# A change to a kernel

A Trainium2 kernel in raw Bass. Each change is traced through the code before it is run; then its result is given, and at the end why.

## The inputs

From the reference program:

~~~python
D_MODEL = 1024
BATCH = 1
SEQ = 1024
DEPTH = 2
N_MIXERS = 3
NORM_EPS = 1e-6
ROPE_THETA = 10000.0
RET_HEADS = 4
RET_QK_DIM = D_MODEL // RET_HEADS
RET_V_DIM = 2 * D_MODEL // RET_HEADS
RET_CHUNK = 128
LRU_WIDTH = -(-(4 * D_MODEL // 3) // 256) * 256
LRU_BLOCKS = 8
LRU_BLOCK_W = LRU_WIDTH // LRU_BLOCKS
LRU_C = 8.0
CONV_WIDTH = 4
SWA_HEAD_DIM = 64
SWA_Q_HEADS = D_MODEL // SWA_HEAD_DIM
SWA_KV_HEADS = 4
SWA_GROUP = SWA_Q_HEADS // SWA_KV_HEADS
SWA_WINDOW = 128
SWA_BLOCK = 128
FFN_HIDDEN = -(-(8 * D_MODEL // 3) // 256) * 256
N_RET = len(range(0, DEPTH, N_MIXERS))
N_LRU = len(range(1, DEPTH, N_MIXERS))
N_SWA = len(range(2, DEPTH, N_MIXERS))
kernel_name = 'hybrid_retention_rglru_swa_sink_decoder'
~~~

The reference program's inputs, by name, type and shape:

~~~text
x: float32 [1, 1024, 1024]
positions: int32 [1, 1024]
mix_norm: float32 [2, 1024]
ffn_norm: float32 [2, 1024]
final_norm: float32 [1024]
ret_w_in: float32 [1, 1024, 6144]
ret_w_out: float32 [1, 2048, 1024]
lru_w_in: float32 [1, 1024, 3072]
lru_conv_w: float32 [1, 4, 1536]
lru_conv_b: float32 [1, 1536]
lru_w_r: float32 [1, 8, 192, 192]
lru_b_r: float32 [1, 8, 192]
lru_w_i: float32 [1, 8, 192, 192]
lru_b_i: float32 [1, 8, 192]
lru_lambda: float32 [1, 1536]
lru_w_out: float32 [1, 1536, 1024]
swa_w_qkv: float32 [0, 1024, 1536]
swa_b_qkv: float32 [0, 1536]
swa_sinks: float32 [0, 16]
swa_w_out: float32 [0, 1024, 1024]
swa_b_out: float32 [0, 1024]
ffn_w_gu: float32 [2, 1024, 5632]
ffn_w_down: float32 [2, 2816, 1024]
~~~

## The kernel

This version passes the check below. Parts that the changes do not touch are left out, as marked.

~~~python
from contextlib import ExitStack
import concourse.bass as bass
from concourse import mybir
from concourse.alu_op_type import AluOpType as ALU
ACT = mybir.ActivationFunctionType
AX_X = mybir.AxisListType.X
F32 = mybir.dt.float32
F32R = mybir.dt.float32r
I32 = mybir.dt.int32
P = 128
D = 1024
S = 1024
KT = D // P
SB = S // P
BANK = 512
EPS = 1e-6
HEADS = 4
DK = D // HEADS
DV = 2 * D // HEADS
LRU = 1536
BLOCK_W = LRU // 8
GT = 3
GROUPS = LRU // (GT * P)
FFN = 2816
CT = 2
CHUNKS = FFN // (CT * P)
RING = 3
# ... lines 28 to 36 left out
NORM_JOBS = 16
JB_NORM = [0]
JB_RET = NORM_JOBS
JB_NORM.append(JB_RET + HEADS * HEAD_JOBS)
JB_FFN = [JB_NORM[1] + NORM_JOBS]
JB_NORM.append(JB_FFN[0] + CHUNKS * CHUNK_JOBS)
JB_LRU = JB_NORM[2] + NORM_JOBS
L_FIRST, L_TURN, L_LAST = 24, 40, 16
# ... lines 45 to 56 stand in the diff
        self.sem, self.base, self.n, self.turn, self.per = sem, 0, 0, None, 0
    def loop(self, turn, per):
        self.turn, self.per, self.start = turn, per, self.n
    def end(self, turns):
        assert self.n - self.start == self.per, (self.n - self.start, self.per)
        self.n = self.start + self.per * turns
        self.turn = None
    def up(self, ins):
        self.n += 1
        ins.then_inc(self.sem, 1)
# ... lines 67 to 69 left out
def build(nc, x, positions, mix_norm, ffn_norm, final_norm, ret_w_in, ret_w_out, lru_w_in, lru_conv_w,
# ... lines 71 to 73 left out
    with ctx:
        def sb(name, cols, dt=F32, stack=ctx):
            return stack.enter_context(nc.sbuf_tensor(name, [P, cols], dt))
        def sem(name):
            return ctx.enter_context(nc.semaphore(name))
        X = sb("residual", SB * D)
        h_hi, h_lo = sb("h_hi", KT * S, F32R), sb("h_lo", KT * S, F32R)
        raw = sb("w_raw", RING * 512)
        w_hi, w_lo = sb("w_hi", RING * 512, F32R), sb("w_lo", RING * 512, F32R)
        T = sb("tmp", 3 * 512)
        R3 = sb("gate_buf", 8 * 512)
        dk = sb("decay_sb", 520)
# ... lines 86 to 92 stand in the diff
        with ExitStack() as one:
            wri_hi, wri_lo = sb("wri_hi", 2304, F32R, one), sb("wri_lo", 2304, F32R, one)
            uc, wri_raw = sb("uc", 3072, F32, one), sb("wri_raw", 1152, F32, one)
        with ExitStack() as one:
            scr = sb("scratch", 9216, F32, one)
        with ExitStack() as one:
            pos = sb("pos", 1024, I32, one)
            turns_i = sb("turns_i", 1024, I32, one)
        b_hi, b_lo = sb("b_hi", SCORE_COLS, F32R), sb("b_lo", SCORE_COLS, F32R)
        assert SCORE_COLS == 4608
        ps = ctx.enter_context(nc.psum_tensor("ps", [P, 8 * BANK], F32))
# ... lines 104 to 109 stand in the diff
            return R3[:, i * 512:(i + n) * 512]
        spare = [xn[:, c:c + 512] for c in (GT * S, GT * S + 512, 4096 + GT * S)]
        r_buf = (t(0), r3(6), dk[:, 0:512], spare[0])
        i_buf = (t(1), spare[1], spare[2])
        s_buf = (r3(7), t(2))
        x_in = [sem(f"x_in{i}") for i in range(SB)]
        vec_in, pos_in, fn_in = sem("vec_in"), sem("pos_in"), sem("fn_in")
        raw_in = [sem(f"raw_in{i}") for i in range(RING)]
        w_rounded, w_ready, w_begun = sem("w_rounded"), sem("w_ready"), sem("w_begun")
# ... lines 119 to 126 stand in the diff
        s_rounded, s_ready = sem("s_rounded"), sem("s_ready")
        g_sig = sem("g_sig")
        v_rounded = sem("v_rounded")
        o_sq, o_var, o_root, o_ready = sem("o_sq"), sem("o_var"), sem("o_root"), sem("o_ready")
        ot_rounded = sem("ot_rounded")
        f_sig, f_rounded, f_ready = sem("f_sig"), sem("f_rounded"), sem("f_ready")
        lam_e, lam_sp = sem("lam_e"), sem("lam_sp")
        wri_in, wri_zero, wri_round, wri_ready = (
            sem("wri_in"), sem("wri_zero"), sem("wri_round"), sem("wri_ready"))
        u_rounded, u_ready = sem("u_rounded"), sem("u_ready")
        gelu_done, gc_ready = sem("gelu_done"), sem("gc_ready")
        r_sig, i_sig, r_tanh, a_exp, t_root = (
            sem("r_sig"), sem("i_sig"), sem("r_tanh"), sem("a_exp"), sem("t_root"))
        l_scan, y_out, y_rounded, y_ready = (
            sem("l_scan"), sem("y_out"), sem("y_rounded"), sem("y_ready"))
        out_ready, out_done = sem("out_ready"), sem("out_done")
# ... lines 143 to 148 stand in the diff
                               (C_CONV, 48, lru_conv_w[0].rearrange("j (k p) -> (j k) p", p=P)),
                               (C_CONVB, 12, lru_conv_b[0].rearrange("(k p) -> k p", p=P)),
                               (C_BR, 12, lru_b_r[0].rearrange("b c -> (b c)").rearrange("(k p) -> k p", p=P)),
                               (C_BI, 12, lru_b_i[0].rearrange("b c -> (b c)").rearrange("(k p) -> k p", p=P)),
                               (C_LAM, 12, lru_lambda[0].rearrange("(k p) -> k p", p=P))):
# ... lines 154 to 161 stand in the diff
                dst = raw[:, slot * 512:(slot + 1) * 512]
                if len(src.shape) == 3:
                    dst = dst.rearrange("p (k n) -> p k n", k=4)
                sp.dma_start(dst, src).then_inc(raw_in[slot], 16)
            def rows(w, kh, col):
# ... lines 167 to 169 left out
            def head(h, first):
                for j in range(HEAD_UNITS):
                    if j < 8:
                        tile, kh = j // 2, j % 2
                        src = rows(ret_w_in[0], kh, (tile // 2) * D + h * DK + (tile % 2) * P)
                    elif j < 24:
                        k = (j - 8) % 8
                        off = (2 * D + HEADS * DV) if j < 16 else 2 * D
                        src = ret_w_in[0][k * P:(k + 1) * P, bass.ds(off + h * DV, DV)]
                    else:
                        nh, k = (j - 24) // 4, (j - 24) % 4
                        src = ret_w_out[0][bass.ds(h * DV + k * P, P), nh * 512:(nh + 1) * 512]
                    load(j % RING, src, None if first and j < RING else
                         last(h * HEAD_UNITS + j, j, not first))
# ... lines 184 to 186 left out
            def ffn(layer):
                def chunk(c, restart):
                    for j in range(CHUNK_UNITS):
                        if j < 8:
                            tile, up, kh = j // 4, (j // 2) % 2, j % 2
                            src = rows(ffn_w_gu[layer], kh, up * FFN + c * (CT * P) + tile * P)
                        else:
                            nh, k = (j - 8) // 2, j % 2
                            src = ffn_w_down[layer][bass.ds(c * (CT * P) + k * P, P), nh * 512:(nh + 1) * 512]
                        load(j % RING, src, last(UB_FFN[layer] + c * CHUNK_UNITS + j, j, restart))
# ... lines 197 to 200 left out
            def gates(g, w, n, behind=None):
                sp.wait_ge(wri_ready, n)
                sp.wait_ge(wri_zero, 1)
# ... lines 204 to 208 left out
                for dst, src in pieces:
                    if behind is not None and dst is pieces[-1][0]:
                        sp.wait_ge(w_ready, behind)
                    sp.dma_start(dst, src).then_inc(wri_in, 16)
            def into(g, gate, u0, waited=False):
                for j in range(6):
                    tile, kh = j // 2, j % 2
                    src = rows(lru_w_in[0], kh, (0 if gate else LRU) + g * (GT * P) + tile * P)
                    load(j % RING, src, None if waited and j == 0 else last(u0 + j, j, False))
# ... lines 218 to 226 left out
            with sp.Fori(1, GROUPS) as g:
                u0 = UB_LRU + g * 18 - 6
                into(g, False, u0)
                gates(g, lru_w_r, 2 * g, last(u0 + 6, 0, False))
                into(g, True, u0 + 6, waited=True)
# ... lines 232 to 235 left out
            sp.wait_ge(psum_free, JB_NORM[3])
            sp.dma_start(scr[:, 0:D], final_norm.rearrange("(a n) -> a n", a=1).to_broadcast([P, D]))\
              .then_inc(fn_in, 16)
            for s in range(SB):
                sp.wait_ge(out_ready, s + 1)
                sp.dma_start(out[0, s * P:(s + 1) * P, :], xn[:, s * D:(s + 1) * D]).then_inc(out_done, 16)
            sp.wait_ge(out_done, 16 * SB)
        @block.gpsimd
        def _(pool):
            nc.gpsimd.memset(ident[:], 0.0).then_inc(ident_ready, 1)
# ... lines 246 to 250 left out
            def split(slot, loads, u, used):
# ... lines 252 to 256 left out
                nc.gpsimd.tensor_copy(w_hi[:, cut], raw[:, cut]).then_inc(w_rounded, 1)
                pool.wait_ge(w_rounded, u + 1)
                nc.gpsimd.tensor_tensor(w_lo[:, cut], raw[:, cut], w_hi[:, cut].bitcast(F32),
                                        ALU.subtract).then_inc(w_ready, 1)
            def head(h, first):
                for j in range(HEAD_UNITS):
                    u, slot = h * HEAD_UNITS + j, j % RING
                    used = None if first and j < RING else u if j < 2 else u - 1
                    split(slot, 16 * (h * (11 if slot < 2 else 10) + j // RING + 1), u, used)
# ... lines 266 to 268 left out
            landed = [HEADS * (11 if slot < 2 else 10) for slot in range(RING)]
            def units(n, u0, before, restart=False):
                for j in range(n):
                    split(j % RING, 16 * (before[j % RING] + j // RING + 1), u0 + j,
                          u0 + j - (0 if restart and j < 2 else 1))
            def ffn(layer, landed):
                def chunk(c, restart):
                    units(CHUNK_UNITS, UB_FFN[layer] + c * CHUNK_UNITS, [c * 4 + n for n in landed], restart)
                chunk(0, layer == 0)
                with pool.Fori(1, CHUNKS) as c:
                    chunk(c, False)
            ffn(0, landed)
            landed = [n + 4 * CHUNKS for n in landed]
            pool.wait_ge(psum_full, JB_LRU)
            nc.gpsimd.memset(wri_raw[:], 0.0).then_inc(wri_zero, 1)
            def gates(g, n, at):
                pool.wait_ge(wri_in, 64 * (n + 1))
                touch(wri_raw[:, 0:1])
                cut = slice(at * 1152, (at + 1) * 1152)
                nc.gpsimd.tensor_copy(wri_hi[:, cut], wri_raw[:]).then_inc(wri_round, 1)
                pool.wait_ge(wri_round, n + 1)
                nc.gpsimd.tensor_tensor(wri_lo[:, cut], wri_raw[:], wri_hi[:, cut].bitcast(F32),
                                        ALU.subtract).then_inc(wri_ready, 1)
            units(6, UB_LRU, landed)
            gates(0, 0, 0)
            units(6, UB_LRU + 6, [n + 2 for n in landed])
            gates(0, 1, 1)
            with pool.Fori(1, GROUPS) as g:
                u0 = UB_LRU + g * 18 - 6
                now = [n + g * 6 - 2 for n in landed]
                units(6, u0, now)
                pool.wait_ge(psum_full, JB_LRU + L_FIRST + (g - 1) * L_TURN + 1)
# ... lines 301 to 307 left out
        def _(pe):
            def free(e):
                pe.wait_ge(psum_free, e - 7)
            def three(o, l_hi, l_lo, r_hi, r_lo, start, stop, begins=False):
                m = nc.tensor.matmul(o, l_hi, r_hi, start=start, stop=False)
                if begins:
                    m.then_inc(w_begun, 1)
                nc.tensor.matmul(o, l_hi, r_lo, start=False, stop=False)
                return nc.tensor.matmul(o, l_lo, r_hi, start=False, stop=stop)
            def rows_unit(j, u, kh, banks):
                pe.wait_ge(w_ready, u + 1)
                for kk in range(4):
                    w = slice((j % RING) * 512 + kk * P, (j % RING) * 512 + (kk + 1) * P)
                    for hf in range(2):
# ... lines 322 to 324 left out
                        if kh == 1 and kk == 3:
                            m.then_inc(psum_full, 1)
            def cols_unit(j, u, k, nk, l_hi, l_lo, at, e0, base, ready=None):
                pe.wait_ge(w_ready, u + 1)
                w = slice((j % RING) * 512, (j % RING + 1) * 512)
                for s in range(SB):
                    if k == 0:
                        free(base + e0 + s)
                    if ready is not None:
                        pe.wait_ge(ready[0], ready[1](s))
                    c = at + s * P
                    m = three(bank(e0 + s), l_hi[:, c:c + P], l_lo[:, c:c + P], w_hi[:, w], w_lo[:, w],
# ... lines 337 to 373 stand in the diff
                    if i == 0:
                        pe.wait_ge(qk_ready, h * 8 + 8)
                    free(base + J_S + i)
                    for d in range(2):
                        kc, qc = (2 + d) * S + c * P, d * S + q
                        m = three(bank(J_S + i, 0, n), a_hi[:, kc:kc + P], a_lo[:, kc:kc + P],
                                  a_hi[:, qc:qc + n], a_lo[:, qc:qc + n], d == 0, d == 1)
                    m.then_inc(psum_full, 1)
                for k in range(KT):
                    cols_unit(16 + k, ub + 16 + k, k, KT, h_hi, h_lo, k * S, J_V, base)
                pe.wait_ge(s_ready, h * 16 + 16)
                for s in range(SB):
                    free(base + J_O + s)
                    pe.wait_ge(psum_free, base + J_V + s + 1)
# ... lines 388 to 393 left out
                    m.then_inc(psum_full, 1)
                for s in range(SB):
                    free(base + J_T + s)
                    pe.wait_ge(o_ready, h * 8 + s + 1)
                    for d in range(4):
                        m = nc.tensor.transpose(bank(J_T + s, d * P, P),
                                                R3[:, s * 512 + d * P:s * 512 + (d + 1) * P], ident[:])
                    m.then_inc(psum_full, 1)
                for nh in range(2):
                    for k in range(4):
# ... lines 404 to 428 stand in the diff
                    for tile in range(GT):
                        for m_i in range(2):
                            e = e0 + (hf * GT + tile) * 2 + m_i
                            free(base + e)
                            if hf == 0 and m_i == 0 and tile < 2:
                                pe.wait_ge(u_ready, 3 * g + 2 + tile)
                            for kt in MEETS[tile]:
                                w = slice(m_i * 1152 + kt * 384 + tile * P, m_i * 1152 + kt * 384 + (tile + 1) * P)
                                r = slice(kt * S + hf * 512, kt * S + (hf + 1) * 512)
                                m = three(bank(e), wri_hi[:, w], wri_lo[:, w], u_hi[:, r], u_lo[:, r],
                                          kt == MEETS[tile][0], kt == MEETS[tile][-1])
                            m.then_inc(psum_full, 1)
            def lru_outof(g, u0, base, e0, nh, y_hi, y_lo):
                for k in range(GT):
                    j = nh * 3 + k
# ... lines 444 to 450 stand in the diff
                base, u0 = JB_LRU + L_FIRST + (g - 1) * L_TURN, UB_LRU + g * 18 - 6
                lru_into(u0, base, 0)
                lru_into(u0 + 6, base, 6)
                for nh in range(2):
                    lru_outof(g - 1, u0 + 12, base, L_OUT + 8 * nh, nh, a_hi, a_lo)
                lru_gates(g, base, L_RI, a_hi, a_lo)
            base, u0 = JB_LRU + L_FIRST + (GROUPS - 2) * L_TURN, UB_LRU + (GROUPS - 1) * 18 - 6
            lru_into(u0, base, 0)
            lru_into(u0 + 6, base, 6)
            lru_outof(GROUPS - 2, u0 + 12, base, L_OUT, 0, a_hi, a_lo)
            lru_gates(GROUPS - 1, base, L_RI_LAST, h_hi, h_lo)
# ... lines 462 to 507 stand in the diff
                nc.scalar.activation(scr[:, (4 + i) * S:(5 + i) * S], scr[:, (2 + i) * S:(3 + i) * S],
                                     ACT.Sin).then_inc(table_out, 1)
                act.wait_ge(table_out, i + 1)
                act.dma_start(rope_dram[i], scr[:, (4 + i) * S:(5 + i) * S]).then_inc(rope_saved, 16)
            act.wait_ge(lam_e, 1)
            nc.scalar.activation(small[:, 12:24], small[:, 0:12], ACT.Exp).then_inc(lam_sp, 1)
            act.wait_ge(rope_saved, 32)
            with act.Fori(0, HEADS) as h:
                base = JB_RET + h * HEAD_JOBS
                act.wait_ge(psum_full, base)
                act.dma_start(R3[:, 0:S], rope_dram[1]).then_inc(rope_in, 16)
                act.dma_start(R3[:, S:2 * S], rope_dram[0]).then_inc(rope_in, 16)
# ... lines 520 to 526 left out
                for s in range(SB):
# ... lines 528 to 530 left out
                    if s >= 3:
                        act.wait_ge(psum_free, base + J_G + s - 2)
                    nc.scalar.activation(t(s % 3), bank(J_G + s), ACT.Sigmoid).then_inc(g_sig, 1)
                for i, (c, q, n) in enumerate(SCORES):
                    act.wait_ge(psum_free, base + J_S + i + 1)
                    nc.scalar.activation(b_hi[:, SCORE_AT[i]:SCORE_AT[i] + n], T[:, (i % 3) * 512:(i % 3) * 512 + n],
                                         ACT.Copy).then_inc(s_rounded, 1)
                for s in range(SB):
                    full(base + J_V + s)
                    nc.scalar.activation(a_hi[:, s * 512:(s + 1) * 512], bank(J_V + s), ACT.Copy)\
                        .then_inc(v_rounded, 1)
                act.wait_ge(s_ready, h * 16 + 16)
                load_sqrt()
                for s in range(SB):
                    full(base + J_O + s)
                    if s >= 3:
                        act.wait_ge(o_sq, h * 8 + s - 2)
# ... lines 548 to 554 stand in the diff
                                         bank(J_T + s).rearrange("p (d n) -> p d n", d=4), ACT.Copy)\
                        .then_inc(ot_rounded, 1)
            def ffn(layer):
                with act.Fori(0, CHUNKS) as c:
                    base, n = JB_FFN[layer] + c * CHUNK_JOBS, (layer * CHUNKS + c) * 4
                    def rounded(i):
                        act.wait_ge(psum_free, base + 2 * i + 2)
                        at = (i // 2) * S + (i % 2) * 512
                        nc.scalar.activation(a_hi[:, at:at + 512], r3(4 + i), ACT.Copy).then_inc(f_rounded, 1)
                    for tile in range(CT):
                        for hf in range(2):
                            i = tile * 2 + hf
                            act.wait_ge(psum_full, base + 4 * tile + hf + 1)
                            nc.scalar.activation(r3(i), bank(4 * tile + 2 * hf), ACT.Sigmoid).then_inc(f_sig, 1)
# ... lines 569 to 580 left out
            def u_round(g, base, u_hi, begun=None, full_to=None):
                for tile in range(GT):
                    if begun is not None and tile < 2:
                        act.wait_ge(w_begun, begun + tile)
                    elif full_to is not None:
                        act.wait_ge(psum_full, full_to)
                    act.wait_ge(psum_free, base + 2 * tile + 2)
                    nc.scalar.activation(u_hi[:, tile * S:(tile + 1) * S], uc[:, tile * S:(tile + 1) * S],
                                         ACT.Copy).then_inc(u_rounded, 1)
            def gate_chain(g, base, e0, y_hi):
                def gates(i):
# ... lines 592 to 595 left out
                    nc.scalar.activation(r_buf[i % 4], bank(e0 + 2 * i), ACT.Sigmoid,
                                         bias=gc_gate[:, 15 + tile:16 + tile]).then_inc(r_sig, 1)
                    full(base + e0 + 2 * i + 1)
                    if i >= 3:
                        act.wait_ge(psum_free, base + e0 + 2 * i - 4)
                    nc.scalar.activation(i_buf[i % 3], bank(e0 + 2 * i + 1), ACT.Sigmoid,
                                         bias=gc_gate[:, 18 + tile:19 + tile]).then_inc(i_sig, 1)
                def tanh_exp(items):
                    for i in items:
# ... lines 605 to 607 left out
                        nc.scalar.activation(s_buf[i % 2], r_buf[i % 4], ACT.Tanh,
                                             scale=gc_gate[:, 21 + i % GT:22 + i % GT]).then_inc(r_tanh, 1)
                    for i in items:
                        act.wait_ge(r_tanh, 6 * g + i + 1)
                        nc.scalar.activation(r_buf[i % 4], r_buf[i % 4], ACT.Exp,
                                             scale=gc_gate[:, i % GT:i % GT + 1]).then_inc(a_exp, 1)
                def roots(items):
                    for i in items:
                        nc.scalar.activation(s_buf[i % 2], s_buf[i % 2], ACT.Sqrt).then_inc(t_root, 1)
                def y_round(items):
                    for i in items:
                        act.wait_ge(y_out, 6 * g + i + 1)
                        act.wait_ge(psum_full, base + e0 + (6 if i < GT else 12))
# ... lines 621 to 641 left out
            gate_chain(0, JB_LRU, 12, a_hi)
            with act.Fori(1, GROUPS - 1) as g:
                base = JB_LRU + L_FIRST + (g - 1) * L_TURN
                gelu(g, base, 6)
                u_round(g, base, a_hi, UB_LRU + g * 18 - 6 + 12 + GT + 2, base + L_RI)
                gate_chain(g, base, L_RI, a_hi)
            base = JB_LRU + L_FIRST + (GROUPS - 2) * L_TURN
            gelu(GROUPS - 1, base, 6)
            u_round(GROUPS - 1, base, h_hi, None, base + L_OUT)
# ... lines 651 to 664 stand in the diff
            def link(ins):
                step.up(ins)
                dve.wait_ge(dve_step, step.now())
# ... lines 668 to 692 stand in the diff
            dve.wait_ge(pos_in, 32)
            ang, tmp, rs, rc = (scr[:, i * S:(i + 1) * S] for i in (6, 7, 2, 3))
            link(nc.vector.tensor_copy(tmp, pos[:]))
            link(TS(ang, tmp, invf[:], None, ALU.mult))
            parts = (6.28125, 0.00193500518798828125, 3.01991598196e-07)
            for unit in (4096.0, 1.0):
                link(TS(tmp, ang, 1.0 / (6.283185307179586 * unit), None, ALU.mult))
                link(nc.vector.tensor_copy(turns_i[:], tmp))
                link(nc.vector.tensor_copy(tmp, turns_i[:]))
                for part in parts:
                    link(STT(ang, tmp, -part * unit, ang, ALU.mult, ALU.add))
            TS(rs, ang, 3.1415925, -3.1415925, ALU.min, ALU.max).then_inc(table_arg, 1)
            dve.wait_ge(table_arg, 1)
            link(STT(rc, rs, -1.0, rs, ALU.mult, ALU.max))
            TS(rc, rc, -1.0, 1.5707963267948966, ALU.mult, ALU.add).then_inc(table_arg, 1)
            lam = cols[:, C_LAM:C_LAM + 12]
            link(TS(small[:, 24:36], lam, -1.0, None, ALU.mult))
            TT(small[:, 0:12], lam, small[:, 24:36], ALU.min).then_inc(lam_e, 1)
# ... lines 711 to 725 left out
            def add(e, le, s, nh):
                c = slice(s * D + nh * 512, s * D + (nh + 1) * 512)
                full(e)
                TT(X[:, c], bank(le), X[:, c], ALU.add).then_inc(psum_free, 1)
            with dve.Fori(0, HEADS) as h:
# ... lines 731 to 733 left out
                for pair in range(2):
# ... lines 735 to 737 left out
                    dve.wait_ge(psum_full, e + 2)
                    TT(ac[0], bank(b), cs[0], ALU.mult)
                    TT(as_[0], bank(b), sn[0], ALU.mult).then_inc(psum_free, 1)
                    TT(ac[1], bank(b + 2), cs[1], ALU.mult)
                    TT(as_[1], bank(b + 2), sn[1], ALU.mult)
                    dve.wait_ge(psum_full, e + 4)
                    TT(bs[0], bank(b + 1), sn[0], ALU.mult)
                    TT(bc[0], bank(b + 1), cs[0], ALU.mult).then_inc(psum_free, 1)
                    TT(bs[1], bank(b + 3), sn[1], ALU.mult).then_inc(psum_free, 1)
                    dve.wait_ge(psum_free, e + 3)
                    TT(ac[0], ac[0], bs[0], ALU.subtract).then_inc(rope_out, 1)
                    dve.wait_ge(rope_out, n + 1)
                    TT(bc[1], bank(b + 3), cs[1], ALU.mult).then_inc(psum_free, 1)
                    TT(as_[0], bc[0], as_[0], ALU.add).then_inc(rope_out, 1)
                    TT(ac[1], ac[1], bs[1], ALU.subtract).then_inc(rope_out, 1)
                    dve.wait_ge(psum_free, e + 4)
                    TT(as_[1], bc[1], as_[1], ALU.add).then_inc(rope_out, 1)
# ... lines 755 to 761 left out
                for s in range(SB):
                    dve.wait_ge(g_sig, h * 8 + s + 1)
                    i = TT(r3(s), bank(J_G + s), t(s % 3), ALU.mult)
                    i.then_inc(psum_free, 1)
                dve.wait_ge(decay_in, h * 16 + 16)
                for i in range(len(SCORES) + 1):
                    if i < len(SCORES):
# ... lines 769 to 771 left out
                        else:
                            dve.wait_ge(psum_free, base + J_S)
# ... lines 774 to 779 left out
                        k.then_inc(psum_free, 1)
                    if i:
                        n, a = SCORES[i - 1][2], SCORE_AT[i - 1]
                        dve.wait_ge(s_rounded, h * 16 + i)
                        TT(b_lo[:, a:a + n], T[:, ((i - 1) % 3) * 512:((i - 1) % 3) * 512 + n],
                           b_hi[:, a:a + n].bitcast(F32), ALU.subtract).then_inc(s_ready, 1)
                for s in range(SB):
                    dve.wait_ge(v_rounded, h * 8 + s + 1)
                    c = slice(s * 512, (s + 1) * 512)
                    i = TT(a_lo[:, c], bank(J_V + s), a_hi[:, c].bitcast(F32), ALU.subtract)
                    i.then_inc(psum_free, 1)
                for s in range(SB):
# ... lines 792 to 798 stand in the diff
                for s in range(SB):
                    TS(r3(s), r3(s), rstd[:, s:s + 1], None, ALU.mult).then_inc(o_ready, 1)
                for s in range(SB):
                    dve.wait_ge(ot_rounded, h * 8 + s + 1)
                    cut = (slice(None), slice(None), slice(s * P, (s + 1) * P))
                    i = TT(b_lo[:, 0:4096].rearrange("p (d n) -> p d n", d=4)[cut],
                           bank(J_T + s).rearrange("p (d n) -> p d n", d=4),
                           b_hi[:, 0:4096].rearrange("p (d n) -> p d n", d=4)[cut].bitcast(F32), ALU.subtract)
                    i.then_inc(psum_free, 1)
# ... lines 808 to 811 left out
            def ffn(layer):
                with dve.Fori(0, CHUNKS) as c:
                    base, n = JB_FFN[layer] + c * CHUNK_JOBS, (layer * CHUNKS + c) * 4
                    for tile in range(CT):
                        for hf in range(2):
# ... lines 817 to 819 left out
                            k.then_inc(psum_free, 1)
                            dve.wait_ge(psum_free, base + 4 * tile + 2 * hf + 1)
                            full(base + 4 * tile + 2 + hf)
                            k = TT(r3(4 + i), r3(4 + i), bank(4 * tile + 2 * hf + 1), ALU.mult)
                            k.then_inc(psum_free, 1)
# ... lines 825 to 839 left out
            def conv(g, base, e0):
                link(take(gc_conv, g))
                for tile in range(GT):
# ... lines 843 to 852 left out
                    i.then_inc(psum_free, 2)
            def gelu_seen(g, e0):
                for tile in range(GT):
                    dve.wait_ge(gelu_done, 3 * g + tile + 1)
                    nc.vector.memset(small[:, 64 + tile:65 + tile], 0.0).then_inc(psum_free, 2)
            def u_split(g, u_hi, u_lo, tiles=range(GT)):
                for tile in tiles:
                    c = slice(tile * S, (tile + 1) * S)
                    dve.wait_ge(u_rounded, 3 * g + tile + 1)
                    TT(u_lo[:, c], uc[:, c], u_hi[:, c].bitcast(F32), ALU.subtract).then_inc(u_ready, 1)
            def gate_chain(g, y_hi, y_lo, meanwhile=None):
                def cut(i):
                    return slice(i % GT * S + i // GT * 512, i % GT * S + i // GT * 512 + 512)
                def gated(items):
                    for i in items:
                        dve.wait_ge(i_sig, 6 * g + i + 1)
                        TT(uc[:, cut(i)], uc[:, cut(i)], i_buf[i % 3], ALU.mult).then_inc(psum_free, 2)
                def scans(items):
                    first = step.now()
# ... lines 872 to 875 left out
                    for j, i in enumerate(items):
                        dve.wait_ge(dve_step, first + j + 1)
                        step.up(TT(uc[:, cut(i)], uc[:, cut(i)], s_buf[i % 2], ALU.mult))
                    for j, i in enumerate(items):
                        dve.wait_ge(dve_step, first + j + 3)
# ... lines 881 to 885 left out
                    for j, i in enumerate(items):
                        dve.wait_ge(l_scan, 6 * g + i + 1)
                        TT(R3[:, cut(i)], uc[:, cut(i)], R3[:, cut(i)], ALU.mult).then_inc(y_out, 1)
# ... lines 889 to 894 left out
                TS(gc_gate[:, 0:3], gc_gate[:, 21:24], -2.0, None, ALU.mult).then_inc(gc_ready, 1)
# ... lines 896 to 929 left out
            for s in range(SB):
                add(base + L_OUT + s, L_OUT + s, s, 0)
            def second_half_out():
                for s in range(SB):
                    add(base + L_RI_LAST + 12 + s, L_RI_LAST + 12 + s, s, 1)
            gate_chain(GROUPS - 1, h_hi, h_lo, second_half_out)
            for nh in range(2):
                for s in range(SB):
                    add(base + L_TURN + nh * 8 + s, nh * 8 + s, s, nh)
            norm(3)
# ... lines 940 to 950 stand in the diff
                    STT(xn[:, s * D:(s + 1) * D], X[:, s * D:(s + 1) * D], rstd[:, s:s + 1], fn,
                        ALU.mult, ALU.mult).then_inc(out_ready, 1)
INS = ["x", "positions", "mix_norm", "ffn_norm", "final_norm", "ret_w_in", "ret_w_out", "lru_w_in",
       "lru_conv_w", "lru_conv_b", "lru_w_r", "lru_b_r", "lru_w_i", "lru_b_i", "lru_lambda", "lru_w_out",
       "ffn_w_gu", "ffn_w_down"]
def constants():
    import numpy as np
    freq = np.float32(10000.0) ** (-np.arange(P, dtype=np.float32) * np.float32(2.0) / np.float32(DK))
    log_gamma = np.log1p(-(2.0 ** (-5.0 - np.arange(HEADS, dtype=np.float64))))
# ... lines 960 to 964 left out
def kernel(**inputs):
# ... lines 966 to 971 left out
    for name, a in {**given, **constants()}.items():
        arrays[f"in_{name}"] = a
        args.append(nc.dram_tensor(f"in_{name}", a.shape, mybir.dt.from_np(a.dtype), kind="ExternalInput").ap())
# ... lines 975 to 978 left out
~~~

## The check

Each version is built for the chip and then run in the instruction-level simulator with its race detector on. The run must end, and the outputs must be finite and agree with the reference within bounds. A version can fail by a data race, a semaphore race, a deadlock, NaN or inf, wrong values, a read of memory that it has not written, or a refusal by the build. The simulator fills memory that was never written with NaN and refuses most reads of bytes that still belong to an earlier tile.

## Change 1, to the kernel above

~~~diff
--- before.py
+++ after.py
@@ -45,12 +45,14 @@
 JB_NORM.append(JB_LRU + L_FIRST + (GROUPS - 1) * L_TURN + L_LAST)
 JB_FFN.append(JB_NORM[3] + NORM_JOBS)
 JOBS = JB_FFN[1] + CHUNKS * CHUNK_JOBS
+JB_NORM.append(JOBS)
 L_OUT, L_RI, L_RI_LAST = 12, 28, 20
 HEAD_UNITS, CHUNK_UNITS = 32, 12
 UB_FFN = [HEADS * HEAD_UNITS]
 UB_LRU = UB_FFN[0] + CHUNKS * CHUNK_UNITS
 UB_FFN.append(UB_LRU + GROUPS * 18)
 UNITS = UB_FFN[1] + CHUNKS * CHUNK_UNITS
+FIRST, FIRST_LRU = (0, 2), (0, 1)
 C_MIX, C_FFN, C_CONV, C_CONVB, C_BR, C_BI, C_LAM = 0, 16, 32, 80, 92, 104, 116
 class Tally:
     def __init__(self, sem):
@@ -86,7 +88,8 @@
         ident = sb("ident", P)
         cols = sb("cols", P)
         gc_conv, gc_gate = sb("gc_conv", 24), sb("gc_gate", 24)
-        ssq, rstd, invf, small = sb("ssq", 8), sb("rstd", 8), sb("invf", 1), sb("small", 72)
+        ssq, rstd, invf, small = sb("ssq", 16), sb("rstd", 8), sb("invf", 1), sb("small", 72)
+        eps = small[:, 70:71]
         with ExitStack() as one:
             xn = sb("xn", SB * D, F32, one)
         a_hi, a_lo = sb("a_hi", 4096, F32R), sb("a_lo", 4096, F32R)
@@ -104,6 +107,9 @@
         rope_dram = nc.dram_tensor("rope_tables", (2, P, S), F32, kind="Internal").ap()
         def bank(e, a=0, n=BANK):
             return ps[:, (e % 8) * BANK + a:(e % 8) * BANK + a + n]
+        def nbank(n, i):
+            b = [b for b in range(8) if b not in (FIRST_LRU if n == 2 else FIRST)][i % 6]
+            return ps[:, b * BANK:(b + 1) * BANK]
         def t(i):
             return T[:, i * 512:(i + 1) * 512]
         def r3(i, n=1):
@@ -119,8 +125,9 @@
         ident_ready, vec_T, cols_ready = sem("ident_ready"), sem("vec_T"), sem("cols_ready")
         psum_full, psum_free = sem("psum_full"), sem("psum_free")
         dve_step, act_step = sem("dve_step"), sem("act_step")
-        n_sq, n_var, n_root, xn_ready, h_rounded = (
-            sem("n_sq"), sem("n_var"), sem("n_root"), sem("xn_ready"), sem("h_rounded"))
+        n_sq, n_sq_dve, n_var, n_root, n_rstd = (
+            sem("n_sq"), sem("n_sq_dve"), sem("n_var"), sem("n_root"), sem("n_rstd"))
+        xn_dve, xn_act, h_rounded = sem("xn_dve"), sem("xn_act"), sem("h_rounded")
         table_arg, table_out, rope_saved = sem("table_arg"), sem("table_out"), sem("rope_saved")
         rope_in, decay_in = sem("rope_in"), sem("decay_in")
         rope_out, qk_rounded, qk_ready = sem("rope_out"), sem("qk_rounded"), sem("qk_ready")
@@ -143,6 +150,8 @@
         block = ctx.enter_context(nc.Block())
         @block.sync
         def _(sp):
+            for s in range(SB):
+                sp.dma_start(X[:, s * D:(s + 1) * D], x[0, s * P:(s + 1) * P, :]).then_inc(x_in[s], 16)
             vec = scr[:, 8 * 1024:8 * 1024 + P]
             for at, n, src in ((C_MIX, 16, mix_norm.rearrange("l (k p) -> (l k) p", p=P)),
                                (C_FFN, 16, ffn_norm.rearrange("l (k p) -> (l k) p", p=P)),
@@ -154,8 +163,6 @@
                 sp.dma_start(vec[at:at + n, :], src).then_inc(vec_in, 16)
             sp.dma_start(pos[:], positions.to_broadcast([P, S])).then_inc(pos_in, 16)
             sp.dma_start(invf[:], inv_freq).then_inc(pos_in, 16)
-            for s in range(SB):
-                sp.dma_start(X[:, s * D:(s + 1) * D], x[0, s * P:(s + 1) * P, :]).then_inc(x_in[s], 16)
             def load(slot, src, ready):
                 if ready is not None:
                     sp.wait_ge(w_ready, ready)
@@ -337,37 +344,57 @@
                               k == 0, k == nk - 1, s == 0)
                     if k == nk - 1:
                         m.then_inc(psum_full, 1)
-            def tile_rows(j, u, base, banks, wait, norm=None):
+            def tile_rows(j, u, base, banks, wait):
                 free(base + wait)
-                if norm is not None:
-                    pe.wait_ge(psum_free, JB_NORM[norm] + 8)
                 rows_unit(j, u, 0, banks)
-                if norm is not None:
-                    pe.wait_ge(psum_free, JB_NORM[norm] + 16)
                 rows_unit(j + 1, u + 1, 1, banks)
-            def norm(n):
-                for k in range(KT):
+            def norm_and_tile(n, u0, banks):
+                e0 = JB_NORM[n]
+                def transposes(k):
                     for hf in range(2):
-                        e = JB_NORM[n] + 2 * k + hf
-                        if e >= 8:
-                            free(e)
+                        i = 2 * k + hf
+                        if n and i == 0:
+                            pe.wait_ge(psum_free, e0)
+                        if i >= 6:
+                            pe.wait_ge(psum_free, e0 + i - 5)
                         for s in range(4):
-                            if k == 0:
-                                pe.wait_ge(xn_ready, 8 * n + hf * 4 + s + 1)
+                            if k in (0, 4):
+                                if hf == 0:
+                                    pe.wait_ge(xn_dve, 8 * n + k + s + 1)
+                                else:
+                                    pe.wait_ge(xn_act, 8 * n + k + s + 1)
                             c = (hf * 4 + s) * D + k * P
-                            m = nc.tensor.transpose(bank(e, s * P, P), xn[:, c:c + P], ident[:])
+                            m = nc.tensor.transpose(nbank(n, i)[:, s * P:(s + 1) * P], xn[:, c:c + P], ident[:])
                         m.then_inc(psum_full, 1)
+                def products(k):
+                    pe.wait_ge(psum_free, e0 + 2 * k + 2)
+                    if k % 4 == 0:
+                        pe.wait_ge(w_ready, u0 + k // 4 + 1)
+                    w = slice(k * P, (k + 1) * P)
+                    for hf in range(2):
+                        r = slice(k * S + hf * 512, k * S + (hf + 1) * 512)
+                        m = three(bank(banks[hf]), w_hi[:, w], w_lo[:, w], h_hi[:, r], h_lo[:, r],
+                                  k == 0, k == KT - 1, k % 4 == 0 and hf == 0)
+                        if k == KT - 1:
+                            m.then_inc(psum_full, 1)
+                for k in range(KT + 2):
+                    if k < KT:
+                        transposes(k)
+                    if k >= 2:
+                        products(k - 2)
             pe.wait_ge(vec_in, 16 * 7)
             pe.wait_ge(ident_ready, 2)
             nc.tensor.transpose(ps[:, 7 * BANK:7 * BANK + P], scr[:, 8 * 1024:8 * 1024 + P],
                                 ident[:]).then_inc(vec_T, 1)
             pe.wait_ge(cols_ready, 1)
-            norm(0)
-            with pe.Fori(0, HEADS) as h:
+            def head(h, first):
                 base, ub = JB_RET + h * HEAD_JOBS, h * HEAD_UNITS
                 for tile in range(4):
                     b = 4 * (tile // 2) + tile % 2
-                    tile_rows(2 * tile, ub + 2 * tile, base, (b, b + 2), b + 2, 0 if tile == 0 else None)
+                    if first and tile == 0:
+                        norm_and_tile(0, ub, FIRST)
+                    else:
+                        tile_rows(2 * tile, ub + 2 * tile, base, (b, b + 2), b + 2)
                 for k in range(KT):
                     cols_unit(8 + k, ub + 8 + k, k, KT, h_hi, h_lo, k * S, J_G, base)
                 for i, (c, q, n) in enumerate(SCORES):
@@ -404,25 +431,35 @@
                         j = 24 + nh * 4 + k
                         cols_unit(j, ub + j, k, 4, b_hi, b_lo, k * S, J_W + nh * 8, base,
                                   (psum_free, lambda s: base + J_T + s + 1) if nh == 0 and k == 0 else None)
+            head(0, True)
+            with pe.Fori(1, HEADS) as h:
+                head(h, False)
             def ffn(layer):
-                with pe.Fori(0, CHUNKS) as c:
+                def chunk(c, first):
                     base, ub = JB_FFN[layer] + c * CHUNK_JOBS, UB_FFN[layer] + c * CHUNK_UNITS
                     for i in range(4):
                         b = 4 * (i // 2) + i % 2
-                        tile_rows(2 * i, ub + 2 * i, base, (b, b + 2), b + 2, 2 * layer + 1 if i == 0 else None)
+                        if first and i == 0:
+                            norm_and_tile(2 * layer + 1, ub, FIRST)
+                        else:
+                            tile_rows(2 * i, ub + 2 * i, base, (b, b + 2), b + 2)
                     for nh in range(2):
                         for k in range(CT):
                             if nh == 0:
                                 pe.wait_ge(f_ready, (layer * CHUNKS + c) * 4 + 2 * k + 2)
                             j = 8 + nh * 2 + k
                             cols_unit(j, ub + j, k, CT, a_hi, a_lo, k * S, 8 + nh * 8, base)
-            norm(1)
+                chunk(0, True)
+                with pe.Fori(1, CHUNKS) as c:
+                    chunk(c, False)
             ffn(0)
-            norm(2)
-            def lru_into(u0, base, e0):
+            def lru_into(u0, base, e0, first=False):
                 for tile in range(GT):
                     e = e0 + 2 * tile
-                    tile_rows(2 * tile, u0 + 2 * tile, base, (e, e + 1), e + 1, 2 if e == 0 else None)
+                    if first and tile == 0:
+                        norm_and_tile(2, u0, FIRST_LRU)
+                    else:
+                        tile_rows(2 * tile, u0 + 2 * tile, base, (e, e + 1), e + 1)
             def lru_gates(g, base, e0, u_hi, u_lo):
                 pe.wait_ge(wri_ready, 2 * g + 2)
                 for hf in range(2):
@@ -444,7 +481,7 @@
                     if nh == 0:
                         pe.wait_ge(y_ready, g * 6 + k + 4)
                     cols_unit(j, u0 + j, k, GT, y_hi, y_lo, k * S, e0, base)
-            lru_into(UB_LRU, JB_LRU, 0)
+            lru_into(UB_LRU, JB_LRU, 0, True)
             lru_into(UB_LRU + 6, JB_LRU, 6)
             lru_gates(0, JB_LRU, 12, a_hi, a_lo)
             with pe.Fori(1, GROUPS - 1) as g:
@@ -462,46 +499,55 @@
             lru_outof(GROUPS - 2, u0 + 12, base, L_RI_LAST + 12, 1, a_hi, a_lo)
             for nh in range(2):
                 lru_outof(GROUPS - 1, u0 + 18, base + L_TURN, 8 * nh, nh, h_hi, h_lo)
-            norm(3)
             ffn(1)
         @block.scalar
         def _(act):
             def full(e):
                 act.wait_ge(psum_full, e + 1)
-            def square_rows(s, n):
-                junk = s % 4 * D
-                nc.scalar.activation(R3[:, junk:junk + D], X[:, s * D:(s + 1) * D], ACT.Square,
-                                     accum_out=ssq[:, s:s + 1]).then_inc(n_sq, 1)
-            def block_ready(n, e, s):
-                act.wait_ge(psum_free, e - 7 + s)
-                if s >= 4:
-                    act.wait_ge(n_sq, 8 * n + s - 3)
+            def square_rows(s, half):
+                c = s * D + half * 512
+                nc.scalar.activation(R3[:, s * 512:(s + 1) * 512], X[:, c:c + 512], ACT.Square,
+                                     accum_out=ssq[:, half * 8 + s:half * 8 + s + 1]).then_inc(n_sq, 1)
             def load_sqrt():
                 nc.scalar.activation(small[:, 71:72], ident[:, 0:1], ACT.Sqrt)
-            def norm(n):
+            def stats(n):
                 if n:
                     load_sqrt()
+                    for s in range(SB):
+                        act.wait_ge(psum_free, JB_NORM[n] - 15 + s)
+                        square_rows(s, 0)
                 for hf in range(2):
                     for s in range(hf * 4, hf * 4 + 4):
                         if n == 0:
                             act.wait_ge(x_in[s], 16)
-                            if s >= 4:
-                                act.wait_ge(n_sq, s - 3)
+                            square_rows(s, 0)
                         else:
-                            block_ready(n, JB_NORM[n], s)
-                        square_rows(s, n)
+                            act.wait_ge(psum_free, JB_NORM[n] - 7 + s)
+                            act.wait_ge(n_sq, 16 * n - 8 + s + 1)
+                            square_rows(s, 1)
                     act.wait_ge(n_var, 2 * n + hf + 1)
                     nc.scalar.activation(rstd[:, hf * 4:hf * 4 + 4], ssq[:, hf * 4:hf * 4 + 4],
-                                         ACT.Sqrt).then_inc(n_root, 1)
+                                         ACT.Sqrt, bias=eps, scale=1.0 / D).then_inc(n_root, 1)
+            def norm(n):
+                stats(n)
+                def scaled(half):
+                    for s in range(4, SB):
+                        c = s * D + half * 512
+                        nc.scalar.activation(xn[:, c:c + 512], X[:, c:c + 512], ACT.Copy,
+                                             scale=rstd[:, s:s + 1]).then_inc(xn_act, 1)
+                act.wait_ge(n_rstd, 2 * n + 2)
+                scaled(0)
                 if n == 0:
                     act.wait_ge(cols_ready, 1)
                 for k in range(KT):
                     for hf in range(2):
-                        e = JB_NORM[n] + 2 * k + hf
-                        full(e)
+                        i = 2 * k + hf
+                        full(JB_NORM[n] + i)
                         g = (C_MIX + (n // 2) * 8 if n % 2 == 0 else C_FFN + (n // 2) * 8) + k
-                        nc.scalar.activation(h_hi[:, k * S + hf * 512:k * S + (hf + 1) * 512], bank(e),
+                        nc.scalar.activation(h_hi[:, k * S + hf * 512:k * S + (hf + 1) * 512], nbank(n, i),
                                              ACT.Copy, scale=cols[:, g:g + 1]).then_inc(h_rounded, 1)
+                    if k == 0:
+                        scaled(1)
             norm(0)
             for i in range(2):
                 act.wait_ge(table_arg, i + 1)
@@ -548,7 +594,7 @@
                     nc.scalar.activation(t(s % 3), bank(J_O + s), ACT.Square,
                                          accum_out=ssq[:, s:s + 1]).then_inc(o_sq, 1)
                 act.wait_ge(o_var, h + 1)
-                nc.scalar.activation(rstd[:], ssq[:], ACT.Sqrt).then_inc(o_root, 1)
+                nc.scalar.activation(rstd[:], ssq[:, 0:SB], ACT.Sqrt).then_inc(o_root, 1)
                 for s in range(SB):
                     full(base + J_T + s)
                     nc.scalar.activation(b_hi[:, 0:4096].rearrange("p (d n) -> p d n", d=4)[:, :, s * P:(s + 1) * P],
@@ -651,14 +697,7 @@
             gate_chain(GROUPS - 1, base, L_RI_LAST, h_hi)
             norm(3)
             ffn(1)
-            load_sqrt()
-            for hf in range(2):
-                for s in range(hf * 4, hf * 4 + 4):
-                    block_ready(4, JOBS, s)
-                    square_rows(s, 4)
-                act.wait_ge(n_var, 8 + hf + 1)
-                nc.scalar.activation(rstd[:, hf * 4:hf * 4 + 4], ssq[:, hf * 4:hf * 4 + 4],
-                                     ACT.Sqrt).then_inc(n_root, 1)
+            stats(4)
         @block.vector
         def _(dve):
             step = Tally(dve_step)
@@ -668,25 +707,40 @@
             def full(e):
                 dve.wait_ge(psum_full, e + 1)
             TT, TS, STT = nc.vector.tensor_tensor, nc.vector.tensor_scalar, nc.vector.scalar_tensor_tensor
+            def inverse_root(n, hf):
+                q = slice(hf * 4, hf * 4 + 4)
+                dve.wait_ge(n_sq, 16 * n + hf * 4 + 4)
+                if n == 0:
+                    dve.wait_ge(n_sq_dve, hf * 4 + 4)
+                TT(ssq[:, q], ssq[:, q], ssq[:, 8 + hf * 4:12 + hf * 4], ALU.add).then_inc(n_var, 1)
+                dve.wait_ge(n_root, 2 * n + hf + 1)
+                nc.vector.reciprocal(rstd[:, q], rstd[:, q]).then_inc(n_rstd, 1)
             def norm(n):
-                for hf in range(2):
-                    q = slice(hf * 4, hf * 4 + 4)
-                    dve.wait_ge(n_sq, 8 * n + hf * 4 + 4)
-                    TS(ssq[:, q], ssq[:, q], 1.0 / D, EPS, ALU.mult, ALU.add).then_inc(n_var, 1)
-                    dve.wait_ge(n_root, 2 * n + hf + 1)
-                    link(nc.vector.reciprocal(rstd[:, q], rstd[:, q]))
-                    for s in range(hf * 4, hf * 4 + 4):
-                        TS(xn[:, s * D:(s + 1) * D], X[:, s * D:(s + 1) * D], rstd[:, s:s + 1], None,
-                           ALU.mult).then_inc(xn_ready, 1)
+                def scaled(half):
+                    for s in range(4):
+                        c = s * D + half * 512
+                        TS(xn[:, c:c + 512], X[:, c:c + 512], rstd[:, s:s + 1], None, ALU.mult)\
+                            .then_inc(xn_dve, 1)
+                inverse_root(n, 0)
+                dve.wait_ge(n_rstd, 2 * n + 1)
+                scaled(0)
+                inverse_root(n, 1)
                 for k in range(KT):
                     for hf in range(2):
-                        e = JB_NORM[n] + 2 * k + hf
+                        i = 2 * k + hf
                         g = (C_MIX + (n // 2) * 8 if n % 2 == 0 else C_FFN + (n // 2) * 8) + k
                         c = slice(k * S + hf * 512, k * S + (hf + 1) * 512)
-                        dve.wait_ge(h_rounded, 16 * n + 2 * k + hf + 1)
-                        i = STT(h_lo[:, c], bank(e), cols[:, g:g + 1], h_hi[:, c].bitcast(F32),
-                                ALU.mult, ALU.subtract)
-                        i.then_inc(psum_free, 1)
+                        dve.wait_ge(h_rounded, 16 * n + i + 1)
+                        STT(h_lo[:, c], nbank(n, i), cols[:, g:g + 1], h_hi[:, c].bitcast(F32),
+                            ALU.mult, ALU.subtract).then_inc(psum_free, 1)
+                    if k == 0:
+                        scaled(1)
+            link(nc.vector.memset(eps, EPS))
+            for s in range(SB):
+                dve.wait_ge(x_in[s], 16)
+                c = s * D + 512
+                STT(scr[:, 2048 + s * 512:2048 + (s + 1) * 512], X[:, c:c + 512], 1.0, X[:, c:c + 512],
+                    ALU.mult, ALU.mult, accum_out=ssq[:, 8 + s:9 + s]).then_inc(n_sq_dve, 1)
             dve.wait_ge(vec_T, 1)
             nc.vector.tensor_copy(cols[:], ps[:, 7 * BANK:7 * BANK + P]).then_inc(cols_ready, 1)
             norm(0)
@@ -792,7 +846,7 @@
                     dve.wait_ge(o_sq, h * 8 + s + 1)
                     i = TT(r3(s), bank(J_O + s), r3(s), ALU.mult)
                     i.then_inc(psum_free, 1)
-                TS(ssq[:], ssq[:], 1.0 / DV, EPS, ALU.mult, ALU.add).then_inc(o_var, 1)
+                TS(ssq[:, 0:SB], ssq[:, 0:SB], 1.0 / DV, EPS, ALU.mult, ALU.add).then_inc(o_var, 1)
                 dve.wait_ge(psum_free, base + J_T)
                 dve.wait_ge(o_root, h + 1)
                 link(nc.vector.reciprocal(rstd[:], rstd[:]))
@@ -940,11 +994,8 @@
             ffn(1)
             fn = scr[:, 0:D]
             for hf in range(2):
-                q = slice(hf * 4, hf * 4 + 4)
-                dve.wait_ge(n_sq, 8 * 4 + hf * 4 + 4)
-                TS(ssq[:, q], ssq[:, q], 1.0 / D, EPS, ALU.mult, ALU.add).then_inc(n_var, 1)
-                dve.wait_ge(n_root, 8 + hf + 1)
-                link(nc.vector.reciprocal(rstd[:, q], rstd[:, q]))
+                inverse_root(4, hf)
+                dve.wait_ge(n_rstd, 8 + hf + 1)
                 if hf == 0:
                     dve.wait_ge(fn_in, 16)
                 for s in range(hf * 4, hf * 4 + 4):
~~~

### Trace

1. The diff, in order.
 - Constants: `JB_NORM` gains `JOBS` as entry 4; `FIRST = (0, 2)` and `FIRST_LRU = (0, 1)` name banks.
 - Buffers: `ssq` grows from 8 to 16 columns; `eps = small[:, 70:71]`; new `nbank(n, i)` picks one of six banks.
 - Semaphores: `n_sq_dve`, `n_rstd`, `xn_dve`, `xn_act` are added and `xn_ready` goes.
 - SP: the X loads move ahead of the vector loads.
 - PE: `norm` and its place in the stream go; `norm_and_tile` interleaves transposes with the first weight tile. Head 0 and chunk 0 are peeled, and `lru_into` takes `first`.
 - ACT: half-row squares, `stats`, `scaled`, Sqrt with bias and scale.
 - DVE: `inverse_root`, half-row scaling of rows 0 to 3, squares of x for norm 0.
 - The final norm uses `stats(4)` and `inverse_root(4, hf)`.
 - No hunk falls in the gpsimd block.

2. Do the `n_sq` counts agree? Norm 0 has 8 ACT squares, so `n_sq` ends at 8. Norm 1 does 8 of half 0 (9 to 16) and 8 of half 1 (17 to 24). `inverse_root` waits `16 * n + hf * 4 + 4`: 4 and 8 for n=0, 20 and 24 for n=1, 68 and 72 for n=4. ACT's own wait `16 * n - 8 + s + 1` is 9 for n=1, s=0, which is half 0 of row 0, the previous writer of that junk slot. For n=0 the second half comes from DVE, and `n_sq_dve` is waited at 4 and 8. The counts match.

3. Does ACT read X too early? The adds free their jobs with nh=0 for all s, then nh=1. Half 0 of row s waits `JB_NORM[n] - 15 + s`, job JB_NORM−16+s freed; half 1 waits `JB_NORM[n] - 7 + s`. `JB_NORM[4]` equals JOBS, so `stats(4)` reads the last chunk's adds. These waits order the reads.

4. Who writes `eps` first? `link(nc.vector.memset(eps, EPS))` is among DVE's first instructions; ACT's Sqrt follows a wait on `n_var`, raised by a later DVE instruction. Among printed lines, `small` is used at 0:36, 64:67 and 71, so column 70 is its own; lines 711 to 725 are left out. The DVE junk occupies `scr` columns 2048 to 6143, clear of `pos` and `turns_i` (0 to 2047) and of `vec` (8192 on). Its reuse as `rs` and `rc` follows the wait for `n_sq_dve` at 8.

5. Could `scaled` write `xn` over `a_hi`/`a_lo` while PE still reads them? DVE reaches `norm(n)` after its sixteen adds, each behind `full(e)`, and ACT's `scaled(0)` waits `n_rstd` at 2n+2, raised by DVE after those. PE's reads are over.

6. PSUM banks. For FIRST, `nbank` cycles 1, 3, 4, 5, 6, 7. Transpose i=6 returns to bank 1 and waits `psum_free` e0+1, meaning i=0 freed; i=15 waits e0+10, freeing i=9. Products accumulate in banks 0 and 2, disjoint from the six. By the Trainium skill's PSUM page, a `first_mm` clears only its own bank's bits on the written quadrants, so the interleaved transposes do not touch the open groups. `products(7)` waits e0+16, so tile 1's banks 1 and 3 are free afterwards. For n=0, bank 7 is first used at i=5, after PE's `cols_ready` wait. No bank conflict appears.

7. Does `psum_full` keep its order? PE raises sixteen for transposes; `products(7)` comes after `transposes(7)` and raises two, hf 0 then hf 1. ACT's `full(JB_NORM[n] + i)` thus names the right transpose. Units also match: `w = slice(k * P, (k + 1) * P)` covers slot 0 for k 0 to 3 and slot 1 for k 4 to 7.

8. Can the interleaving wait on something that needs later transposes? PE issues `transposes(0)`, `transposes(1)`, `transposes(2)`, then `products(0)`, and only then `transposes(3)`. At `products(0)` PE waits `psum_free` e0+2 and, since k % 4 == 0, `pe.wait_ge(w_ready, u0 + k // 4 + 1)`, i.e. `w_ready` at u0+1. By then `psum_full` has risen by 6 from e0.
 - Norm 0: u0 = 0; Pool's first split in `head` carries `used = None`, and none of the printed Pool lines before it waits on `psum_full` (lines 246 to 250 and 252 to 256 are left out).
 - The half-1 scaling: `transposes(4)` needs `xn_dve` and `xn_act` past 8n+4, given after the k=0 evacuations. It does not need a product.
 - Norm 1: the printed `ffn(0, landed)` goes directly to `units`, with no printed wait on the norm's transposes.

9. Norm 2 is different. The Pool stream reads, in order:
 `ffn(0, landed)`, `pool.wait_ge(psum_full, JB_LRU)`, `nc.gpsimd.memset(wri_raw[:], 0.0)`, then after the definition of `gates`, `units(6, UB_LRU, landed)`.
 `JB_LRU = JB_NORM[2] + NORM_JOBS`, so with e0 = JB_NORM[2] the wait asks for `psum_full` at e0+16: all sixteen transposes of norm 2.

10. Is unit UB_LRU split before that wait? UB_LRU = 128 + 11·12 = 260. `w_ready` rises once per `split`; after 128 head units and 132 chunk units it is 260. Unit 260 is the first of `units(6, UB_LRU, landed)`, behind the wait. PE's `products(0)` of `norm_and_tile(2, UB_LRU, FIRST_LRU)` needs 261.

11. Can `psum_full` reach e0+16 otherwise? PE matmuls and transposes are its only incrementers in the printed lines, and its value is the job number everywhere it is waited on. PE stands at e0+6 after i = 0 to 5. Transposes 6 to 15 follow `products(0)` in PE's program, and the sequencer does not pass an unmet wait. Pool waits for e0+16, PE waits for `w_ready` 261, which only Pool gives. ACT then stops at `full(e0 + 6)`, DVE at `h_rounded`. Before the change `norm(2)` issued all sixteen transposes before `lru_into`, so Pool's wait was met first; the move of the products into the norm closes the cycle.

12. Remaining places. Norm 3 precedes `ffn(1)`, whose printed Pool lines stop before it. Peeling head 0 and chunk 0 only substitutes a Python integer in the printed uses. `accum_out` on `scalar_tensor_tensor` is new on DVE; the Trainium skill does not say which operation it sums with for that instruction, so some doubt remains there.

13. Weighing: steps 2 to 7 close. The cycle of steps 9 to 11 is independent of timing and lies on every schedule, in the middle of the run and ahead of any output comparison. The run should stop at norm 2, with Pool held on `psum_full` and PE on `w_ready`: a deadlock is forecast.

Verdict before the run: it deadlocks (chance of passing: 4 in 100).

### Result

The version deadlocked.

~~~text
DeadlockException: Deadlock detected!
simulate(): machine quiescent with 64 timeline(s) still parked — deadlock:
  core 0 I-10287: parked on SemWait { wait: SyncWait { sync_type: semaphore, id: 131, ant_name: Some("h_rounded"), wait_mode: sem_ge_imm, wait_value: Some(39), wait_reg: None }, receive_overhead_ns: 7 }
  core 0 I-1690: parked on SemWait { wait: SyncWait { sync_type: semaphore, id: 120, ant_name: Some("psum_full"), wait_mode: sem_ge_imm, wait_value: Some(600), wait_reg: None }, receive_overhead_ns: 35 }
  core 0 I-535: parked on SemWait { wait: SyncWait { sync_type: semaphore, id: 115, ant_name: Some("w_ready"), wait_mode: sem_ge_imm, wait_value: Some(261), wait_reg: None }, receive_overhead_ns: 0 }
[cut]
~~~

## Trying a fix

Steps 9 to 11 found it. `h_rounded` 39 is DVE at norm 2, i=6; `psum_full` 600 is Pool's JB_LRU; `w_ready` 261 is PE's `products(0)`. The message is cut. Pool's memset needs only retention's reads of `b_lo` finished, so `JB_NORM[2]` suffices.

~~~diff
--- before.py
+++ after.py
@@ -287,5 +287,5 @@
             ffn(0, landed)
             landed = [n + 4 * CHUNKS for n in landed]
-            pool.wait_ge(psum_full, JB_LRU)
+            pool.wait_ge(psum_full, JB_NORM[2])
             nc.gpsimd.memset(wri_raw[:], 0.0).then_inc(wri_zero, 1)
             def gates(g, n, at):
~~~

PE raises `psum_full` to `JB_NORM[2]` with the last products of ffn(0), before norm 2, so Pool can split units 260 and 261. `wri_raw` lies over `b_lo`, whose last printed PE reads precede that count, and apart from `xn`; a left-out use of those bytes in norm 2 is unlikely. The greater risk is what the deadlock hid: the sum taken by `accum_out` in the vector squares, column 70 of `small`, or left-out waits around norm 3. Chance of passing: 84 in 100.

The patched version passed the check.

The run confirms that the earlier count breaks the cycle, and the detector raised no race; the patched version was not run on a chip. The patch cures the fault and gives up no part of the change. The cause gives "`w_ready` 261" to PE; I-535 is lower than I-1690 and the SP block stands first, so that line is likely SP's, before it reloads slot 0. That `JB_NORM[2]` suffices rested partly on left-out lines.

## Why change 1 failed

The rule comes from the code: two streams stop for good when each one's wait precedes, in its own stream, an increment that the other's wait cannot be met without. In the passing kernel the same Pool line was safe because `norm(2)` issued every transpose before `lru_into`, and no transpose needed a weight split. A chip would hang too (not run).

The trace in hindsight. The forecast before the first run was right, by the real cause; steps 9 to 11 decided it. That PE itself stands at its `w_ready` wait is read from the code and not from the cut message, whose `w_ready` line is likely SP's.

Step 4 rested in part on left-out lines for column 70 of `small`, and step 8 on left-out Pool lines. The doubt in step 12 over `accum_out` on `scalar_tensor_tensor` is settled for the simulator, since the patched version keeps it and passes; for the chip it stays open (not run). The trace named no second fault, and the run showed none.

To carry over. When a change interleaves weight-dependent products into a block of jobs that used to finish first, check each other engine's wait on that block's job count that stands before the split supplying those weights.
